# A change to a kernel

A Trainium2 kernel in Tile for eight cores. Each change is traced through the code before it is run; then its result is given, and at the end why.

## The inputs

From the reference program:

~~~python
D_MODEL = 2048
BATCH = 1
SEQ = 256
DEPTH = 2
GRID_W = 64
CTX_LEN = 256
HEAD_DIM = 128
BLOCK = 128
ROPE_THETA = 10000.0
EPS = 1e-6
NEG_INF = -1e30
A_HEADS = 8
A_KV_HEADS = 2
A_GROUP = A_HEADS // A_KV_HEADS
WINDOW = 128
A_WIDTH = A_HEADS * HEAD_DIM
A_KV = A_KV_HEADS * HEAD_DIM
B_WIDTH = 1024
HYENA_ORDER = 2
HYENA_BANDS = 16
HYENA_EMB = 1 + 2 * HYENA_BANDS
HYENA_HID = 64
SHORT_CONV = 3
DECAY_TARGET = 1e-2
DECAY_MAX = abs(math.log(DECAY_TARGET)) / 0.3
DECAY_MIN = abs(math.log(DECAY_TARGET)) / 1.5
C_HEADS = 8
C_KV_HEADS = 2
C_GROUP = C_HEADS // C_KV_HEADS
C_WIDTH = C_HEADS * HEAD_DIM
C_KV = C_KV_HEADS * HEAD_DIM
M_HEADS = 8
Q_LORA = 512
KV_LORA = 256
NOPE_DIM = 128
ROPE_DIM = 64
V_DIM = 128
QK_DIM = NOPE_DIM + ROPE_DIM
M_WIDTH = M_HEADS * V_DIM
BRANCH = A_WIDTH + B_WIDTH
EVEN_SPLIT = (A_WIDTH, A_KV, A_KV, 3 * B_WIDTH, BRANCH)
ODD_SPLIT = (C_WIDTH, C_KV, C_KV, Q_LORA, KV_LORA, ROPE_DIM, BRANCH)
EVEN_IN = sum(EVEN_SPLIT)
~~~

The reference program's inputs, by name, type and shape, before any split over the cores:

~~~text
x: bfloat16 [1, 256, 2048]
c: bfloat16 [1, 2048]
ctx: bfloat16 [1, 256, 2048]
c_ctx: bfloat16 [2048]
ada_w: bfloat16 [2, 2048, 6144]
ada_b: bfloat16 [2, 6144]
norm_g: bfloat16 [2, 2048]
w_out: bfloat16 [2, 2048, 2048]
ev_w_in: bfloat16 [1, 2048, 6656]
ev_qn_g: bfloat16 [1, 128]
ev_kn_g: bfloat16 [1, 128]
ev_sink: bfloat16 [1, 8]
ev_conv_w: bfloat16 [1, 3, 3072]
ev_conv_b: bfloat16 [1, 3072]
hy_w1: bfloat16 [1, 33, 64]
hy_b1: bfloat16 [1, 64]
hy_f1: bfloat16 [1, 64]
hy_w2: bfloat16 [1, 64, 64]
hy_b2: bfloat16 [1, 64]
hy_f2: bfloat16 [1, 64]
hy_w3: bfloat16 [1, 64, 4096]
hy_bias: bfloat16 [1, 2, 1024]
od_w_in: bfloat16 [1, 2048, 4416]
od_qn_g: bfloat16 [1, 128]
od_kn_g: bfloat16 [1, 128]
od_cq_g: bfloat16 [1, 512]
od_ckv_g: bfloat16 [1, 256]
od_wuq: bfloat16 [1, 512, 1536]
od_wukv: bfloat16 [1, 256, 2048]
od_mq_g: bfloat16 [1, 192]
od_mk_g: bfloat16 [1, 192]
~~~

## The kernel

This version passes the check below. Parts that the changes do not touch are left out, as marked.

~~~python
import math
import numpy as np
import ml_dtypes
import concourse.bass as bass
from concourse import mybir
BF = mybir.dt.bfloat16
F32 = mybir.dt.float32
FR = mybir.dt.float32r
ALU = mybir.AluOpType
ACT = mybir.ActivationFunctionType
AX = mybir.AxisListType
CB = ("core_a", "core_b", "hbm")
G8 = [list(range(8))]
EPS = 1e-6
L = 256
def input_shard_spec():
    return {
        "w_out": (None, None, CB),
        "od_wuq": (None, None, CB),
        "od_wukv": (None, None, CB),
        "ev_sink": (None, CB),
    }
def _tables():
    t = {}
    def rope(n_rot):
        pos = np.arange(L)
        row, col = (pos // 64).astype(np.float32), (pos % 64).astype(np.float32)
        nf = n_rot // 4
        inv = (10000.0 ** (-np.arange(nf, dtype=np.float32) / nf)).astype(np.float32)
        ang = np.concatenate([row[:, None] * inv, col[:, None] * inv], -1).astype(np.float32)
        c, s = np.cos(ang).T, np.sin(ang).T
        return np.stack([np.concatenate([c, c], 0), np.concatenate([s, s], 0)], 1).astype(np.float32)
# ... lines 33 to 37 left out
    t["rope128x"] = rx
    def perm(n):
        h = n // 2
        p = np.zeros((n, n), np.float32)
        for d in range(h):
            p[d, d + h] = -1.0
            p[d + h, d] = 1.0
        return p.T.copy()
# ... lines 46 to 74 left out
def kernel(tc, ins, outs):
    nc = tc.nc
    V, S, P, T, DQ = nc.vector, nc.scalar, nc.gpsimd, nc.tensor, nc.sync
    pid = nc.partition_id()
    tabs = {k: nc.inline_tensor(v, name="tab_" + k) for k, v in _tables().items()}
    ds = bass.ds
    import contextlib
    es = contextlib.ExitStack()
    with es:
        cp = es.enter_context(tc.sbuf_pool(name="cp", bufs=1))
        wp = es.enter_context(tc.sbuf_pool(name="wp", bufs=1))
        phase = [None, None]
        def next_phase(name):
            if phase[0] is not None:
                phase[0].__exit__(None, None, None)
            phase[0] = tc.sbuf_pool(name=name, bufs=1, reuse_waits="tile") if name else None
            if name:
                phase[1] = phase[0].__enter__()
        next_phase("p1")
        accp = es.enter_context(tc.psum_pool(name="accp", bufs=4))
        up = es.enter_context(tc.psum_pool(name="up", bufs=1))
        mp = es.enter_context(tc.psum_pool(name="mp", bufs=2))
        def acc(shape=(128, 512), dt=F32):
            return accp.tile(list(shape), dt, name="acc", tag="acc")
        def misc(shape=(128, 512), dt=F32):
            return mp.tile(list(shape), dt, name="misc", tag="misc")
        def mm(out, lhsT, rhs, start, stop):
            T.matmul(out, lhsT, rhs, start=start, stop=stop)
        def tmp(shape, dt, tag, bufs=None):
            return phase[1].tile(list(shape), dt, name=tag, tag=tag, bufs=bufs)
        I32 = mybir.dt.int32
        def rsqrt(dst, src, scale, n, p=128, its=2):
            x = tmp((128, n), F32, f"rsx{n}", 2)[0:p]
            V.tensor_scalar(x, src, scale, EPS, op0=ALU.mult, op1=ALU.add)
            i = tmp((128, n), I32, f"rsi{n}", 2)[0:p]
            V.tensor_scalar(i, x.bitcast(I32), 1, None, op0=ALU.logical_shift_right)
            V.tensor_scalar(dst.bitcast(I32), i, -1.0, float(0x5F3759DF), op0=ALU.mult, op1=ALU.add)
            V.tensor_scalar(x, x, -0.5, None, op0=ALU.mult)
            a = tmp((128, n), F32, f"rsa{n}", 2)[0:p]
            for _ in range(its):
                V.tensor_tensor(a, dst, x, op=ALU.mult)
                V.tensor_tensor(a, a, dst, op=ALU.mult)
                V.scalar_tensor_tensor(dst, a, 1.5, dst, op0=ALU.add, op1=ALU.mult)
        def gathers(items):
            with tc.collective(replica_groups=G8, shared_outs=[d for d, _ in items], sems=len(items)) as cc:
                for i, (d, s) in enumerate(items):
                    cc.remote_dma_broadcast_einops(d, s, remote_sem=cc.sems[i], repeat="R p f -> S p R f")
                for i, (d, s) in enumerate(items):
                    cc.wait_inc(cc.sems[i], 16, acquire=[d])
        EN = mybir.EngineType
        man = tc.manual_schedule(engines={EN.SP, EN.PE, EN.DVE, EN.Activation})
        man.__enter__()
        kvh = pid // 4
        tb = pid % 4
        def after(dst, src):
            DQ.dma_start(out=dst[0:1, 0, 0:2], in_=src[0:1, 0, 0:2])
        hv = cp.tile([4, 64], BF, name="hv")
# ... lines 132 to 134 left out
        S.dma_start(out=hw2[:], in_=ins["hy_w2"][0])
        zf = tmp((33, 256), F32, "zf")
        S.dma_start(out=zf[:], in_=tabs["zfeat"][:, :])
        hw1 = tmp((33, 64), BF, "hw1")
        S.dma_start(out=hw1[:], in_=ins["hy_w1"][0])
        xo = tmp((128, 4, 256), BF, "xo")
        for s, nm in enumerate(("x", "ctx")):
            DQ.dma_start(out=xo[:, 2 * s:2 * s + 2, :], in_=ins[nm][0].rearrange("(a p) n -> p a n", p=128)[:, :, ds(pid * 256, 256)])
        ident = cp.tile([128, 128], F32, name="ident")
        DQ.dma_start(out=ident[:], in_=tabs["ident"][:, :])
        adaw = {}
        def load_ada(l, part, hold=False):
            w = wp.tile([128, 16, 256], BF, name=f"ada{l}{part}", tag="ada", bufs=2)
            if hold:
                V.tensor_copy(w[0:1, 0, 0:4], ss[0:1, :])
            DQ.dma_start(out=w[:], in_=ins["ada_w"][l].rearrange("(k p) n -> p k n", p=128)[:, :, ds(pid * 256 + part * 2048, 256)])
            adaw[l, part] = w
        vb = cp.tile([32, 128], BF, name="vb")
        V.memset(vb[:], 0.0)
        ones_m = cp.tile([128, 128], F32, name="ones_m")
        V.memset(ones_m[:], 1.0)
        ones128 = cp.tile([128, 128], FR, name="ones128")
        V.tensor_scalar(ones128[:], ones_m[:], 1.0 / 128, None, op0=ALU.mult)
        ones1 = cp.tile([128, 128], FR, name="ones1")
        V.tensor_copy(ones1[:], ones_m[:])
        onesb = cp.tile([128, 128], BF, name="onesb")
        V.memset(onesb[:], 1.0)
        ss = cp.tile([128, 4], F32, name="ss")
# ... lines 163 to 165 left out
        identb = cp.tile([128, 128], BF, name="identb")
        crow = cp.tile([32, 128], BF, name="crow")
        P.dma_start(out=crow[0:16, :], in_=ins["c"][0].rearrange("(k p) -> k p", p=128))
        P.dma_start(out=crow[16:32, :], in_=ins["c_ctx"][:].rearrange("(k p) -> k p", p=128))
        va = cp.tile([8, 256], BF, name="va")
# ... lines 171 to 174 left out
        def vrow(name, src, n, w=128):
            r = sum(x[1] for x in rows.values())
            rows[name] = (r, n)
            DQ.dma_start(out=vb[r:r + n, 0:w], in_=src)
        wev = ins["ev_w_in"][0].rearrange("(k p) n -> p k n", p=128)
        W0 = {}
        def w4(name, shape=(128, 16, 128)):
            return wp.tile(list(shape), BF, name=name, tag="w4", bufs=6)
        def load_w0(name, off, hold=None):
            w = w4("w0" + name)
            if hold is not None:
                after(w, hold)
            DQ.dma_start(out=w[:], in_=wev[:, :, ds(off, 128)])
            W0[name] = w
        HYO = 1536
# ... lines 190 to 209 left out
        U0 = {(c, hl): wp.tile([128, 8, 512], BF, name=f"U0{c}{hl}", tag="u0" + "abcd"[2 * c + hl]) for c in range(2) for hl in range(2)}
        wod = ins["od_w_in"][0].rearrange("(k p) n -> p k n", p=128)
        w1a = [wp.tile([128, 4, 1024], BF, name=f"w1a{i}") for i in range(2)]
        def load_w1a(i):
            if i > 1:
                w1a.append(wp.tile([128, 4, 1024], BF, name=f"w1a{i}", tag=f"ob{i - 2}"))
            DQ.dma_start(out=w1a[i][:], in_=wod[:, 4 * i:4 * i + 4, 1024:2048])
# ... lines 217 to 237 left out
        R = {"wo0": []}
        dft = wp.tile([128, 2, 512], FR, name="dft", tag="dft")
        idft = wp.tile([128, 4, 256], FR, name="idft", tag="idft")
        r128x = cp.tile([128, 2, 128], F32, name="r128x")
        perm = cp.tile([128, 128], F32, name="perm")
        r128 = cp.tile([128, 2, 256], F32, name="r128")
        sink = cp.tile([128, 1], BF, name="sink")
        mask = cp.tile([128, 2, 256], BF, name="mask")
        def stat_gather(ssl, name):
            SG = cp.tile([128, 8, 4], F32, name="SG" + name)
            gathers([(SG[:], ssl)])
            tot = cp.tile([128, 4], F32, name="tot" + name)
            V.tensor_reduce(tot[:], SG[:].rearrange("p r i -> p i r"), axis=AX.X, op=ALU.add)
            r = cp.tile([128, 4], F32, name="rst" + name)
            rsqrt(r[:], tot[:], 1.0 / 2048, 4)
            return r
        def rows_bc(r, n=4, out=None):
            pb = out if out is not None else misc((128, 512))
            for i in range(n):
                dh = tmp((128, 128), BF, "rdh", 4)
                S.activation(dh[:], identb[:], ACT.Copy, scale=r[:, i:i + 1])
                dl = tmp((128, 128), BF, "rdl", 4)
                V.scalar_tensor_tensor(dl[:], identb[:], r[:, i:i + 1], dh[:], op0=ALU.mult, op1=ALU.subtract)
                mm(pb[:, i * 128:(i + 1) * 128], onesb[:], dh[:], True, False)
                mm(pb[:, i * 128:(i + 1) * 128], onesb[:], dl[:], False, True)
            return pb
# ... lines 264 to 268 left out
        scb = cp.tile([128, 2, 2, 16], BF, name="scb")
        V.tensor_copy(scb[:, 0].rearrange("p s k -> p (s k)"), cs[:])
        V.tensor_tensor(scb[:, 1].rearrange("p s k -> p (s k)"), cs[:], scb[:, 0].rearrange("p s k -> p (s k)"), op=ALU.subtract)
        xown = cp.tile([128, 2, 512], BF, name="xown")
# ... lines 273 to 276 left out
        V.tensor_copy(xown[:], pxo[:])
        pva = misc((128, 2, 8), BF)
        for c in range(2):
            T.transpose(pva[:, c, :], va[:, c * 128:(c + 1) * 128], identb[0:8, 0:8])
        vaT = cp.tile([128, 2, 8], F32, name="vaT")
        V.tensor_copy(vaT[:], pva[:])
        phv = misc((64, 4), BF)
        T.transpose(phv[:], hv[:], identb[0:4, 0:4])
        hvT = cp.tile([64, 4], F32, name="hvT")
# ... lines 286 to 291 left out
        def ada(l, part):
            pa = misc((128, 2, 2, 2))
            for c in range(2):
                for k in range(16):
                    mm(pa[:, c], adaw[l, part][:, k, c * 128:(c + 1) * 128], scb[:, :, :, k], k == 0, k == 15)
            s = tmp((128, 2, 2), F32, "adas", 2)
            r = cp.tile([128, 2, 2], F32, name=f"adar{l}{part}")
            S.copy(s[:], pa[:, :, 1, :])
            for c in range(2):
                V.scalar_tensor_tensor(r[:, c, :], pa[:, c, 0, :], vaT[:, c, 3 * l + part:3 * l + part + 1], s[:, c, :], op0=ALU.add, op1=ALU.add)
            if part == 1:
                for c in range(2):
                    V.tensor_scalar(r[:, c, :], r[:, c, :], 1.0, vaT[:, c, 6 + l:7 + l], op0=ALU.add, op1=ALU.mult)
            adar[l, part] = r
        rst = stat_gather(ss[:], "0")
        prb = rows_bc(rst, out=acc())
        ada(0, 1)
        xn = tmp((128, 2, 512), F32, "xn")
# ... lines 310 to 318 left out
        for c in range(2):
            for hl in range(2):
                us[c, hl] = tmp((128, 512), BF, f"us{c}{hl}")
            for s in range(2):
                sl = slice(s * 256, s * 256 + 256)
                S.activation(us[c, 0][:, sl], xa[:, c, sl], ACT.Identity, bias=adar[0, 0][:, c, s:s + 1])
            for s in range(2):
                sl = slice(s * 256, s * 256 + 256)
                V.scalar_tensor_tensor(us[c, 1][:, sl], xa[:, c, sl], adar[0, 0][:, c, s:s + 1], us[c, 0][:, sl], op0=ALU.add, op1=ALU.subtract)
        gathers([(U0[c, hl][:], us[c, hl][:]) for c in range(2) for hl in range(2)])
        w0tail()
        wo0 = R["wo0"]
        TWO_PI = 2 * math.pi
        C1 = 6.28125
        C2 = float(np.float32(TWO_PI - C1))
        C3 = TWO_PI - C1 - C2
        MAGIC = 12582912.0
        def sin_layer(ps, bi, fi):
            a = tmp((64, 256), F32, "sina")
            V.tensor_scalar(a[:], ps, hvT[:, bi:bi + 1], hvT[:, fi:fi + 1], op0=ALU.add, op1=ALU.mult)
            n = tmp((64, 256), F32, "sinn")
            V.tensor_scalar(n[:], a[:], 1.0 / TWO_PI, MAGIC, op0=ALU.mult, op1=ALU.add)
            V.tensor_scalar(n[:], n[:], MAGIC, None, op0=ALU.subtract)
            for cc_ in (C1, C2, C3):
                V.scalar_tensor_tensor(a[:], n[:], -cc_, a[:], op0=ALU.mult, op1=ALU.add)
            V.tensor_scalar(a[:], a[:], 3.1415925, -3.1415925, op0=ALU.min, op1=ALU.max)
            h = tmp((64, 256), F32, "sinh", 2)
            S.activation(h[:], a[:], ACT.Sin)
            return h
        PIECES = [(c, hl) for c in range(2) for hl in range(2)]
        def piece(ps, nm, pi, last=3, first=0):
            c, hl = PIECES[pi]
            for R in range(8):
                mm(ps[:], W0[nm][:, 2 * R + c, :], U0[c, hl][:, R, :], pi == first and R == 0, pi == last and R == 7)
        p1 = misc((64, 256))
        mm(p1[:], hw1f[:], zf[:], True, True)
        h1 = sin_layer(p1[:], 0, 1)
        pz, px1, px2, pgb = acc(), acc(), acc(), acc()
        piece(pz, "z", 0)
        p2 = misc((64, 256))
        mm(p2[:], hw2f[:], h1[:], True, True)
        piece(px1, "x1", 0)
        h2 = sin_layer(p2[:], 2, 3)
        h2h = tmp((64, 2, 256), BF, "h2h")
        V.tensor_copy(h2h[:, 0, :], h2[:])
        V.tensor_tensor(h2h[:, 1, :], h2[:], h2h[:, 0, :], op=ALU.subtract)
        piece(pz, "z", 1)
        piece(px1, "x1", 1)
        sd = tmp((128, 2, 2, 2, 128), FR, "sd")
        hab = tmp((128, 2, 2, 2, 128), FR, "hab")
        for c in range(2):
            ph = misc((128, 4, 128))
            for h in range(2):
                mm(ph[:], h2h[:, h, c * 128:(c + 1) * 128], hw3[:], h == 0, h == 1)
# ... lines 373 to 376 left out
            S.activation(hab[:, c], hd[:], ACT.Abs)
            V.tensor_tensor(sd[:, c, 0], hd[:, :, 0, :], hd[:, :, 1, :], op=ALU.add)
            V.tensor_tensor(sd[:, c, 1], hd[:, :, 0, :], hd[:, :, 1, :], op=ALU.subtract)
        piece(pz, "z", 2)
        piece(px1, "x1", 2)
        pn = misc((128, 2, 2, 128))
        for c in range(2):
            mm(pn[:], ones1[:], hab[:, c], c == 0, c == 1)
        hn = tmp((128, 2, 2, 128), F32, "hn")
        S.copy(hn[:], pn[:])
        hin = tmp((128, 2, 128), F32, "hin")
        V.tensor_tensor(hin[:], hn[:, :, 0, :], hn[:, :, 1, :], op=ALU.add)
        V.reciprocal(hin[:], hin[:])
        piece(pz, "z", 3)
        piece(px1, "x1", 3)
        pvb = misc((128, 32), BF)
        T.transpose(pvb[:], vb[:], identb[0:32, 0:32])
        vbT = cp.tile([128, 32], F32, name="vbT")
        V.tensor_copy(vbT[:], pvb[:])
        def vec(name, i=0, n=128):
            c = rows[name][0] + i
            return vbT[0:n, c:c + 1]
        piece(px2, "x2", 0)
        pk = up.tile([128, 4, 2, 128], F32, name="pk", tag="u")
        for ft in range(4):
            for c in range(2):
                mm(pk[:, ft], dft[:, c, ft * 128:(ft + 1) * 128], sd[:, c, 0 if ft < 2 else 1], c == 0, c == 1)
        pny = misc((128, 2, 128))
        for c in range(2):
            mm(pny[:], dft[:, c, 256:384], sd[:, c, 0], c == 0, c == 1)
        KA = cp.tile([128, 2, 2, 128], F32, name="KA")
        KB = cp.tile([128, 2, 2, 128], F32, name="KB")
        KD = cp.tile([128, 2, 2, 128], F32, name="KD")
        for ft in range(2):
            V.tensor_tensor(KA[:, ft], pk[:, ft], hin[:], op=ALU.mult)
            V.tensor_tensor(KB[:, ft], pk[:, 2 + ft], hin[:], op=ALU.mult)
        V.memset(KB[0:1, 0], 0.0)
        S.copy(KD[:], KA[:])
        V.tensor_tensor(KD[0:1, 0], pny[0:1], hin[0:1], op=ALU.mult)
        next_phase("p2")
        def conv3(ps, si):
            taps = [vec("cw", 3 * j + si) for j in range(3)]
            o = tmp((128, 2, 256), F32, f"cv{si}")
            pv = ps[:].rearrange("p (s t) -> p s t", s=2)
            S.activation(o[:], pv, ACT.Identity, scale=taps[1], bias=vec("cb", si))
            V.scalar_tensor_tensor(o[:, :, 1:256], pv[:, :, 0:255], taps[0], o[:, :, 1:256], op0=ALU.mult, op1=ALU.add)
            V.scalar_tensor_tensor(o[:, :, 0:255], pv[:, :, 1:256], taps[2], o[:, :, 0:255], op0=ALU.mult, op1=ALU.add)
            return o
        def lc_tr(zt):
            pzt = misc((128, 2, 2, 128))
            for c in range(2):
                for s in range(2):
                    T.transpose(pzt[:, c, s, :], zt[:, s, c * 128:(c + 1) * 128], ident[:])
            zT = tmp((128, 2, 256), FR, "zT")
            S.copy(zT[:], pzt[:].rearrange("p c s n -> p c (s n)"))
            return zT
        def lc_dft(zT, order):
            pu = up.tile([128, 4, 2, 128], F32, name="pu", tag="u")
            for ft in range(4):
                for c in range(2):
                    mm(pu[:, ft], dft[:, c, ft * 128:(ft + 1) * 128], zT[:, c], c == 0, c == 1)
            Y = tmp((128, 4, 2, 128), FR, "Y")
            bc = lambda K: K[:, :, order:order + 1, :].to_broadcast([128, 2, 2, 128])
            m1 = tmp((128, 2, 2, 128), F32, "m1")
            m2 = tmp((128, 2, 2, 128), F32, "m2")
            V.tensor_tensor(m1[:], pu[:, 0:2], bc(KA), op=ALU.mult)
            V.tensor_tensor(m2[:], pu[:, 2:4], bc(KB), op=ALU.mult)
            V.tensor_tensor(Y[:, 0:2], m1[:], m2[:], op=ALU.subtract)
            m3 = tmp((128, 2, 2, 128), F32, "m1")
            m4 = tmp((128, 2, 2, 128), F32, "m2")
            V.tensor_tensor(m3[:], pu[:, 2:4], bc(KD), op=ALU.mult)
            V.tensor_tensor(m4[:], pu[:, 0:2], bc(KB), op=ALU.mult)
            V.tensor_tensor(Y[:, 2:4], m3[:], m4[:], op=ALU.add)
            return Y
        def lc_inv(Y, zt, order, xm, zname):
            py = misc((128, 2, 256))
            for s in range(2):
                for fc in range(4):
                    mm(py[:, s], Y[:, fc, s, :], idft[:, fc, :], fc == 0, fc == 3)
            zn = tmp((128, 2, 256), F32, zname)
            V.scalar_tensor_tensor(zn[:], zt[:], vec("hb", order), py[:], op0=ALU.mult, op1=ALU.add)
            V.tensor_tensor(zn[:], zn[:], xm, op=ALU.mult)
            return zn
        def tokss(ps, n, d, r_name, its=2):
            sq = tmp((128, 512), FR, "sq")
            S.activation(sq[0:d, 0:n], ps, ACT.Square)
            pss = misc((128, 4, 2))
            for i in range(n // 128):
                mm(pss[:, i, :], sq[0:d, i * 128:(i + 1) * 128], ones1[0:d, 0:2], True, True)
            r = tmp((128, 4), F32, r_name)
            rsqrt(r[:, 0:n // 128], pss[:, 0:n // 128, 0], 1.0 / d, n // 128, its=its)
            return r
        def gained(ps, g, n, d=128):
            o = tmp((128, 512), F32, "hq", 2)
            S.activation(o[0:d, 0:n], ps, ACT.Copy, scale=g)
            return o
        def headnorm(ps, g, n, d=128):
            r = tokss(ps, n, d, "hnr")
            o = gained(ps, g, n, d)
            pb = rows_bc(r, n // 128)
            V.tensor_tensor(o[0:d, 0:n], o[0:d, 0:n], pb[0:d, 0:n], op=ALU.mult)
            return o
        def rope(o, n, tab, pm, d=128):
            pr = misc((128, 512))
            mm(pr[0:d, 0:n], pm, o[0:d, 0:n], True, True)
            m = tmp((128, 256), F32, "ropem")
            V.tensor_tensor(m[0:d, 0:n], pr[0:d, 0:n], tab[:, 1, :], op=ALU.mult)
            m2 = tmp((128, 256), F32, "ropem2")
            V.tensor_tensor(m2[0:d, 0:n], o[0:d, 0:n], tab[:, 0, :], op=ALU.mult)
            V.tensor_tensor(o[0:d, 0:n], m2[0:d, 0:n], m[0:d, 0:n], op=ALU.add)
        def split(dst, src):
            S.copy(dst[0], src)
            V.tensor_tensor(dst[1], src, dst[0], op=ALU.subtract)
        def gate(ps, n=512, tag="gate"):
            th = tmp((128, n), F32, "gth")
            S.activation(th[:, 0:n], ps, ACT.Tanh, scale=0.5)
            g = tmp((128, n), F32, tag)
            V.scalar_tensor_tensor(g[:, 0:n], th[:, 0:n], 1.0, ps, op0=ALU.add, op1=ALU.mult)
            return g
        z = conv3(pz, 2)
        x1 = conv3(px1, 0)
        piece(px2, "x2", 1)
        zT = lc_tr(z)
        piece(px2, "x2", 2)
        Y = lc_dft(zT, 0)
        piece(px2, "x2", 3)
        piece(pgb, "gb", 0)
        x2 = conv3(px2, 1)
        z2 = lc_inv(Y, z, 0, x1[:], "z2")
        piece(pgb, "gb", 1)
        zT = lc_tr(z2)
        piece(pgb, "gb", 2)
        Y = lc_dft(zT, 1)
        piece(pgb, "gb", 3)
        gb = gate(pgb[:], tag="gateb")
        xg = tmp((128, 2, 256), F32, "xg")
        V.scalar_tensor_tensor(xg[:].rearrange("p s t -> p (s t)"), x2[:].rearrange("p s t -> p (s t)"), 0.5, gb[:], op0=ALU.mult, op1=ALU.mult)
        pq = acc()
        piece(pq, "q", 0)
        piece(pq, "q", 1)
        ob = lc_inv(Y, z2, 1, xg[:], "cv0")
        obhl = [tmp((128, 512), BF, f"obhl{i}") for i in range(2)]
        split((obhl[0][:], obhl[1][:]), ob[:].rearrange("p s t -> p (s t)"))
        piece(pq, "q", 2)
        piece(pq, "q", 3)
        qsc = cp.tile([128, 4], F32, name="qsc")
        V.tensor_scalar(qsc[:, 0:1], vec("eq"), 128 ** -0.5, None, op0=ALU.mult)
        V.tensor_scalar(qsc[:, 1:2], vec("oq"), 128 ** -0.5, None, op0=ALU.mult)
        V.tensor_scalar(qsc[:, 2:3], vec("mqn"), 192 ** -0.5, None, op0=ALU.mult)
        V.tensor_scalar(qsc[:, 3:4], vec("mqr"), 192 ** -0.5, None, op0=ALU.mult)
        nsk = cp.tile([128, 2], F32, name="nsk")
        V.tensor_copy(nsk[:, 0:1], sink[:])
        V.tensor_scalar(nsk[:, 1:2], nsk[:, 0:1], -1.0, None, op0=ALU.mult)
        pkk = acc((128, 128))
        pvo = acc((128, 128))
        for i, (c, hl) in enumerate(PIECES):
            for R in range(8):
                mm(pkk[:], W0["k"][:, 2 * R + c, :], U0[c, hl][:, R, ds(tb * 128, 128)], i == 0 and R == 0, i == 3 and R == 7)
        sqq = tmp((128, 512), FR, "sq")
        S.activation(sqq[:], pq[:], ACT.Square)
        qn = gained(pq[:], qsc[:, 0:1], 512)
        sqk = tmp((128, 128), FR, "sqk")
        S.activation(sqk[:], pkk[:], ACT.Square)
        kn = gained(pkk[:], vec("ek"), 128)
        for c in range(2):
            for R in range(8):
                mm(pvo[:], U0[c, 0][:, R, ds(tb * 128, 128)], W0["v"][:, 2 * R + c, :], c == 0 and R == 0, c == 1 and R == 7)
        pssq = misc((128, 5, 2))
        for i in range(4):
            mm(pssq[:, i, :], sqq[:, i * 128:(i + 1) * 128], ones1[:, 0:2], True, True)
        mm(pssq[:, 4, :], sqk[:], ones1[:, 0:2], True, True)
        r5 = tmp((128, 5), F32, "r5")
        rsqrt(r5[:], pssq[:, :, 0], 1.0 / 128, 5)
        rq0 = r5
        pga = acc()
        piece(pga, "ga", 0, 2)
        prk = rows_bc(r5[:, 4:5], 1)
        V.tensor_tensor(kn[:, 0:128], kn[:, 0:128], prk[:, 0:128], op=ALU.mult)
        piece(pga, "ga", 2, 2)
        kvs = tmp((128, 384), BF, "kvs")
        S.copy(kvs[:, 256:384], pvo[:])
        rope(kn, 128, r128x, perm[:])
        split((kvs[:, 0:128], kvs[:, 128:256]), kn[:, 0:128])
        OB = [wp.tile([128, 8, 512], BF, name=f"OB{i}", tag=f"ob{i}") for i in range(2)]
        gathers([(OB[i][:], obhl[i][:]) for i in range(2)])
        KVG0 = wp.tile([128, 8, 384], BF, name="KVG0", tag="oa")
        gathers([(KVG0[:], kvs[:])])
        rope(qn, 256, r128, perm[:])
        qhl = tmp((128, 2, 512), BF, "qhl")
        split((qhl[:, 0, :], qhl[:, 1, :]), qn[:])
        ga = gate(pga[:], tag="gatea")
        ada(0, 2)
        ada(1, 1)
        load_ada(1, 0)
        load_ada(1, 2)
        khl = tmp((128, 2, 512), BF, "khl")
        v0 = tmp((128, 4, 128), BF, "v0")
        for h in range(2):
            V.tensor_copy(khl[:, h, :].rearrange("p (r t) -> p r t", r=4), KVG0[:, ds(kvh * 4, 4), h * 128:(h + 1) * 128])
        V.tensor_copy(v0[:], KVG0[:, ds(kvh * 4, 4), 256:384])
        PASS = ((0, 0), (0, 1), (1, 0))
        def softmax(ps, nk, nr, r, snk=None):
            m = tmp((128, 1), F32, "sm_m", 4)
            V.tensor_reduce(m[:], ps[:, 0:nk], axis=AX.X, op=ALU.max)
            nm = tmp((128, 1), F32, "sm_nm", 4)
            if snk is not None:
                V.tensor_scalar(nm[:], m[:], nr, snk[:, 1:2], op0=ALU.mult, op1=ALU.min)
            else:
                V.tensor_scalar(nm[:], m[:], nr, None, op0=ALU.mult)
            e = tmp((128, 512), BF, "sm_e", 3)
            zs = tmp((128, 2), F32, "sm_z", 4)
            S.activation(e[:, 0:nk], ps[:, 0:nk], ACT.Exp, bias=nm[:], scale=r, accum_out=zs[:, 0:1])
            if snk is not None:
                S.activation(zs[:, 1:2], snk[:, 0:1], ACT.Exp, bias=nm[:])
                V.tensor_tensor(zs[:, 0:1], zs[:, 0:1], zs[:, 1:2], op=ALU.add)
            rz = tmp((128, 1), F32, "sm_rz", 4)
            V.reciprocal(rz[:], zs[:, 0:1])
            dg = tmp((128, 128), BF, "sm_dg", 3)
            V.tensor_scalar(dg[:], identb[:], rz[:], 0.5, op0=ALU.mult, op1=ALU.mult)
            return e, dg
        def av(e, dg, nk, oT, q0, vch):
            pp = misc((128, 512))
            n = nk // 128
            for c in range(n):
                mm(pp[:, c * 128:(c + 1) * 128], e[:, c * 128:(c + 1) * 128], dg[:], True, True)
            pT = tmp((128, 512), BF, "sm_pT", 2)
            V.tensor_copy(pT[:, 0:nk], pp[:, 0:nk])
            for c in range(n):
                mm(oT[:, q0:q0 + 128], vch(c), pT[:, c * 128:(c + 1) * 128], c == 0, c == n - 1)
        nrq0 = tmp((128, 4), F32, "nrq0")
        V.tensor_scalar(nrq0[:], rq0[:, 0:4], -1.0, None, op0=ALU.mult)
        pup = up.tile([128, 2, 512], F32, name="pup", tag="u")
        def score0(qt):
            lat = qt < 2
            nk, k0 = (512, 0) if lat else (256, 256)
            ps = pup[:, qt % 2, :]
            for n_, (a, b) in enumerate(PASS):
                mm(ps[:, 0:nk], qhl[:, a, qt * 128:(qt + 1) * 128], khl[:, b, k0:512], n_ == 0, n_ == 2 and not lat)
            if lat:
                mm(ps[:, 0:256], identb[:], mask[:, qt, :], False, True)
            return nk, softmax(ps, nk, nrq0[:, qt:qt + 1], rq0[:, qt:qt + 1], nsk)
        def av0(st, qt):
            nk, (e, dg) = st
            av(e, dg, nk, po, qt * 128, (lambda c: v0[:, c, :]) if qt < 2 else (lambda c: v0[:, 2 + c, :]))
        pys = [acc(), acc()]
        def wout0(c, ob_, w, first, last):
            for R in range(8):
                mm(pys[c][:], w[:, R, c * 128:(c + 1) * 128], ob_[:, R, :], first and R == 0, last and R == 7)
        po = acc()
        st = [score0(0), score0(1)]
        wout0(0, OB[0], wo0[1], True, False)
        av0(st[0], 0)
        st.append(score0(2))
        av0(st[1], 1)
        st.append(score0(3))
        wout0(1, OB[0], wo0[1], True, False)
        av0(st[2], 2)
        av0(st[3], 3)
        oa = tmp((128, 512), BF, "oa")
        V.tensor_tensor(oa[:], po[:], ga[:], op=ALU.mult)
        OA = wp.tile([128, 8, 512], BF, name="OA", tag="oa")
        gathers([(OA[:], oa[:])])
        wout0(0, OB[1], wo0[1], False, False)
        wout0(1, OB[1], wo0[1], False, False)
        w1r = wp.tile([128, 16, 320], BF, name="w1r", tag="w1r")
        after(w1r, OB[1])
        DQ.dma_start(out=w1r[:], in_=wod[:, :, 2048:2368])
        load_w1a(2)
        load_w1a(3)
        wuq = wp.tile([128, 4, 192], BF, name="wuq")
        DQ.dma_start(out=wuq[:], in_=ins["od_wuq"][0].rearrange("(k p) n -> p k n", p=128))
        wukv = wp.tile([128, 2, 256], BF, name="wukv")
        DQ.dma_start(out=wukv[:], in_=ins["od_wukv"][0].rearrange("(k p) n -> p k n", p=128))
        perm64 = cp.tile([64, 64], F32, name="perm64")
        DQ.dma_start(out=perm64[:], in_=tabs["perm64"][:, :])
        r128o = cp.tile([128, 2, 32], F32, name="r128o")
        DQ.dma_start(out=r128o[:], in_=tabs["rope128"][:, :, ds(pid * 32, 32)])
        r64o = cp.tile([64, 2, 32], F32, name="r64o")
        DQ.dma_start(out=r64o[:], in_=tabs["rope64"][:, :, ds(pid * 32, 32)])
        ada(1, 0)
        ada(1, 2)
        next_phase("p3")
        hs = wp.tile([128, 2, 512], F32, name="hs", tag="ada", bufs=2)
        sq1 = wp.tile([128, 2, 512], FR, name="sq1", tag="idft")
        ha = wp.tile([128, 2, 512], F32, name="ha", tag="ada", bufs=2)
        for c in range(2):
            wout0(c, OA, wo0[0], False, True)
            for s in range(2):
                sl = slice(s * 256, s * 256 + 256)
                V.scalar_tensor_tensor(hs[:, c, sl], pys[c][:, sl], adar[0, 2][:, c, s:s + 1], xown[:, c, sl], op0=ALU.mult, op1=ALU.add)
                S.activation(sq1[:, c, sl], hs[:, c, sl], ACT.Square)
        pss = misc((128, 4, 2))
        for i in range(4):
            for c in range(2):
                mm(pss[:, i, :], sq1[:, c, i * 128:(i + 1) * 128], ones1[:, 0:2], c == 0, c == 1)
        ss1 = cp.tile([128, 4], F32, name="ss1")
        V.tensor_copy(ss1[:], pss[:, :, 0])
        for c in range(2):
            for s in range(2):
                sl = slice(s * 256, s * 256 + 256)
                S.activation(ha[:, c, sl], hs[:, c, sl], ACT.Copy, scale=adar[1, 1][:, c, s:s + 1])
        rst1 = stat_gather(ss1[:], "1")
        rb1 = rows_bc(rst1, 4, out=acc())
        ut = tmp((128, 8, 2, 2, 2, 32), BF, "ut")
        ul = [tmp((128, 2, 256), BF, f"ul{i}") for i in range(2)]
        for c in range(2):
            V.tensor_tensor(ha[:, c, :], ha[:, c, :], rb1[:], op=ALU.mult)
            for s in range(2):
                src = ha[:, c, s * 256:s * 256 + 256].rearrange("p (S t) -> p S t", S=8)
                b = adar[1, 0][:, c, s:s + 1]
                S.activation(ut[:, :, c, 0, s, :], src, ACT.Identity, bias=b)
                V.scalar_tensor_tensor(ut[:, :, c, 1, s, :], src, b, ut[:, :, c, 0, s, :], op0=ALU.add, op1=ALU.subtract)
        for c in range(2):
            S.copy(ul[0][:, c, :].rearrange("p (S t) -> p S t", S=8), ut[:, :, c, 0, 0, :])
            V.tensor_copy(ul[1][:, c, :].rearrange("p (S t) -> p S t", S=8), ut[:, :, c, 1, 0, :])
        Utok = wp.tile([128, 8, 256], BF, name="Utok", tag="dft")
        UG = [wp.tile([128, 8, 512], BF, name=f"UG{i}", tag="u0" + "ca"[i]) for i in range(2)]
        with tc.collective(replica_groups=G8, shared_outs=[Utok[:], UG[0][:], UG[1][:]], sems=3) as cc:
            cc.remote_dma_broadcast_einops(Utok[:], ut[:].rearrange("p S c h s t -> p S (c h s t)"), remote_sem=cc.sems[0], rearrange="R p S f -> S p R f")
            for i in range(2):
                cc.remote_dma_broadcast_einops(UG[i][:], ul[i][:].rearrange("p c t -> p (c t)"), remote_sem=cc.sems[1 + i], repeat="R p f -> S p R f")
            cc.wait_inc(cc.sems[0], 16, acquire=[Utok[:]])
            for i in range(2):
                cc.wait_inc(cc.sems[1 + i], 16, acquire=[UG[i][:]])
        w1q = w4("w1q")
        after(w1q, Utok)
        DQ.dma_start(out=w1q[:], in_=wod[:, :, ds(pid * 128, 128)])
        w1g = [w4(f"w1g{h}") for h in range(2)]
        for h in range(2):
            after(w1g[h], Utok)
            DQ.dma_start(out=w1g[h][:], in_=wod[:, :, ds(pid * 128 + 2368 + 1024 * h, 128)])
        r64 = cp.tile([64, 2, 256], F32, name="r64")
        DQ.dma_start(out=r64[0:1, 0, 0:1].bitcast(BF), in_=W0["v"][0:1, 0, 0:2])
        DQ.dma_start(out=r64[:], in_=tabs["rope64"][:, :, :])
        wo1 = [w4(f"wo1{i}", (128, 8, 256)) for i in range(2)]
# ... lines 712 to 736 left out
        UT = Utok[:].rearrange("p r (c h x) -> p r c h x", c=2, h=2)
# ... lines 738 to 752 left out
        lat_hl = lambda R, c: UT[:, R, c, :, 0:32]
        def multinorm(tiles, gs, n, d, scale):
            pss = misc((128, 64))
            for i, o in enumerate(tiles):
                sq = tmp((128, 64), FR, "msq", 4)
                S.activation(sq[0:d, 0:n], o[0:d, 0:n], ACT.Square)
                mm(pss[:, 0:n], ones128[0:d, :], sq[0:d, 0:n], i == 0, i == len(tiles) - 1)
            r = tmp((128, 64), F32, "mr", 2)
            rsqrt(r[:, 0:n], pss[:, 0:n], scale, n)
            for o, g in zip(tiles, gs):
                V.scalar_tensor_tensor(o[0:d, 0:n], o[0:d, 0:n], g, r[0:d, 0:n], op0=ALU.mult, op1=ALU.mult)
# ... lines 764 to 773 left out
        KVa = wp.tile([128, 8, 512], BF, name="KVa", tag="u0b")
# ... lines 775 to 785 left out
        KVb = wp.tile([128, 8, 512], BF, name="KVb", tag="u0d")
# ... lines 787 to 797 left out
        def mqg(a, h):
            o = 256 + 64 * a + 32 * h
            return KVa[:, :, o:o + 32]
        def mkvg(a, h):
            o = 128 * a + 64 * h
            return KVa[:, :, o:o + 64]
        def krg(h):
            return KVb[0:64, :, 384 + 64 * h:448 + 64 * h]
# ... lines 806 to 842 left out
        KG = KVb[:, :, 0:256].rearrange("p r (a f) -> p r a f", a=2)
        V.tensor_copy(k1[:].rearrange("p h r t -> p r h t"), KG[:, :, ds(kvh, 1), :].rearrange("p r o (h t) -> p r (o h) t", h=2))
        v1T = tmp((128, 8, 64), BF, "v1T")
        VG = KVb[:, :, 256:384].rearrange("p r (a t) -> p r a t", a=2)
# ... lines 847 to 853 left out
        V.tensor_scalar(nrq1[:, 0:2], rq1[:, 0:2], -1.0, None, op0=ALU.mult)
        def score_c(qt):
            qs = slice(qt * 128, (qt + 1) * 128)
            ps = acc()
            for n_, (a, b) in enumerate(PASS):
                mm(ps[:], q1hl[:, a, qs], k1[:, b].rearrange("p r t -> p (r t)"), n_ == 0, n_ == 2)
            return softmax(ps, 512, nrq1[:, qt:qt + 1], rq1[:, qt:qt + 1])
        def score_m(qt):
            qs = slice(qt * 128, (qt + 1) * 128)
            ps = acc()
            for n_, (a, b) in enumerate(PASS):
                mm(ps[:], qmnhl[:, a, qs], kmnhl[:, b, :], n_ == 0, False)
            for n_, (a, b) in enumerate(PASS):
                mm(ps[:], qmrhl[:, a, qs], krg(b), False, n_ == 2)
            return softmax(ps, 512, -1.0, 1.0)
        o1 = [tmp((128, 256), BF, f"o1{i}") for i in range(2)]
        OG = [wp.tile([128, 8, 256], BF, name=f"OG{i}", tag=("oa", "idft")[i]) for i in range(2)]
        st = [score_c(0), score_c(1)]
        po1 = acc()
        for qt in range(2):
# ... lines 874 to 877 left out
        for qt in range(2):
# ... lines 879 to 891 left out
        FO = [wp.tile([128, 8, 256], BF, name=f"FO{a}", tag="u0" + "ca"[a]) for a in range(2)]
# ... lines 893 to 897 left out
~~~

## The check

Each version is built for the chip and then run in the instruction-level simulator with its race detector on. The run must end, and the outputs must be finite and agree with the reference within bounds. A version can fail by a data race, a semaphore race, a deadlock, NaN or inf, wrong values, a read of memory that it has not written, or a refusal by the build. The simulator fills memory that was never written with NaN and refuses most reads of bytes that still belong to an earlier tile. Tile gives a tile its slot at its first write; tiles of one tag take their slots in the order in which the code first writes them, while other ready work may be reordered; a deadlock over slots is found when the kernel is built.

## Change 1, to the kernel above

~~~diff
--- before.py
+++ after.py
@@ -345,6 +345,8 @@
             h = tmp((64, 256), F32, "sinh", 2)
             S.activation(h[:], a[:], ACT.Sin)
             return h
+        def utile():
+            return [up.tile([128, 2, 2, 128], F32, name=f"u{i}", tag=f"u{i}") for i in range(2)]
         PIECES = [(c, hl) for c in range(2) for hl in range(2)]
         def piece(ps, nm, pi, last=3, first=0):
             c, hl = PIECES[pi]
@@ -396,11 +398,20 @@
         def vec(name, i=0, n=128):
             c = rows[name][0] + i
             return vbT[0:n, c:c + 1]
+        def conv3(ps, si, o=None):
+            taps = [vec("cw", 3 * j + si) for j in range(3)]
+            o = o if o is not None else tmp((128, 2, 256), F32, f"cv{si}")
+            pv = ps[:].rearrange("p (s t) -> p s t", s=2)
+            S.activation(o[:], pv, ACT.Identity, scale=taps[1], bias=vec("cb", si))
+            V.scalar_tensor_tensor(o[:, :, 1:256], pv[:, :, 0:255], taps[0], o[:, :, 1:256], op0=ALU.mult, op1=ALU.add)
+            V.scalar_tensor_tensor(o[:, :, 0:255], pv[:, :, 1:256], taps[2], o[:, :, 0:255], op0=ALU.mult, op1=ALU.add)
+            return o
+        z = conv3(pz, 2, wp.tile([128, 2, 256], F32, name="cvz", tag="oa"))
         piece(px2, "x2", 0)
-        pk = up.tile([128, 4, 2, 128], F32, name="pk", tag="u")
+        pk = utile()
         for ft in range(4):
             for c in range(2):
-                mm(pk[:, ft], dft[:, c, ft * 128:(ft + 1) * 128], sd[:, c, 0 if ft < 2 else 1], c == 0, c == 1)
+                mm(pk[ft // 2][:, ft % 2], dft[:, c, ft * 128:(ft + 1) * 128], sd[:, c, 0 if ft < 2 else 1], c == 0, c == 1)
         pny = misc((128, 2, 128))
         for c in range(2):
             mm(pny[:], dft[:, c, 256:384], sd[:, c, 0], c == 0, c == 1)
@@ -408,20 +419,12 @@
         KB = cp.tile([128, 2, 2, 128], F32, name="KB")
         KD = cp.tile([128, 2, 2, 128], F32, name="KD")
         for ft in range(2):
-            V.tensor_tensor(KA[:, ft], pk[:, ft], hin[:], op=ALU.mult)
-            V.tensor_tensor(KB[:, ft], pk[:, 2 + ft], hin[:], op=ALU.mult)
+            V.tensor_tensor(KA[:, ft], pk[0][:, ft], hin[:], op=ALU.mult)
+            V.tensor_tensor(KB[:, ft], pk[1][:, ft], hin[:], op=ALU.mult)
         V.memset(KB[0:1, 0], 0.0)
         S.copy(KD[:], KA[:])
         V.tensor_tensor(KD[0:1, 0], pny[0:1], hin[0:1], op=ALU.mult)
         next_phase("p2")
-        def conv3(ps, si):
-            taps = [vec("cw", 3 * j + si) for j in range(3)]
-            o = tmp((128, 2, 256), F32, f"cv{si}")
-            pv = ps[:].rearrange("p (s t) -> p s t", s=2)
-            S.activation(o[:], pv, ACT.Identity, scale=taps[1], bias=vec("cb", si))
-            V.scalar_tensor_tensor(o[:, :, 1:256], pv[:, :, 0:255], taps[0], o[:, :, 1:256], op0=ALU.mult, op1=ALU.add)
-            V.scalar_tensor_tensor(o[:, :, 0:255], pv[:, :, 1:256], taps[2], o[:, :, 0:255], op0=ALU.mult, op1=ALU.add)
-            return o
         def lc_tr(zt):
             pzt = misc((128, 2, 2, 128))
             for c in range(2):
@@ -431,21 +434,21 @@
             S.copy(zT[:], pzt[:].rearrange("p c s n -> p c (s n)"))
             return zT
         def lc_dft(zT, order):
-            pu = up.tile([128, 4, 2, 128], F32, name="pu", tag="u")
+            pu = utile()
             for ft in range(4):
                 for c in range(2):
-                    mm(pu[:, ft], dft[:, c, ft * 128:(ft + 1) * 128], zT[:, c], c == 0, c == 1)
+                    mm(pu[ft // 2][:, ft % 2], dft[:, c, ft * 128:(ft + 1) * 128], zT[:, c], c == 0, c == 1)
             Y = tmp((128, 4, 2, 128), FR, "Y")
             bc = lambda K: K[:, :, order:order + 1, :].to_broadcast([128, 2, 2, 128])
             m1 = tmp((128, 2, 2, 128), F32, "m1")
             m2 = tmp((128, 2, 2, 128), F32, "m2")
-            V.tensor_tensor(m1[:], pu[:, 0:2], bc(KA), op=ALU.mult)
-            V.tensor_tensor(m2[:], pu[:, 2:4], bc(KB), op=ALU.mult)
+            V.tensor_tensor(m1[:], pu[0][:], bc(KA), op=ALU.mult)
+            V.tensor_tensor(m2[:], pu[1][:], bc(KB), op=ALU.mult)
             V.tensor_tensor(Y[:, 0:2], m1[:], m2[:], op=ALU.subtract)
             m3 = tmp((128, 2, 2, 128), F32, "m1")
             m4 = tmp((128, 2, 2, 128), F32, "m2")
-            V.tensor_tensor(m3[:], pu[:, 2:4], bc(KD), op=ALU.mult)
-            V.tensor_tensor(m4[:], pu[:, 0:2], bc(KB), op=ALU.mult)
+            V.tensor_tensor(m3[:], pu[1][:], bc(KD), op=ALU.mult)
+            V.tensor_tensor(m4[:], pu[0][:], bc(KB), op=ALU.mult)
             V.tensor_tensor(Y[:, 2:4], m3[:], m4[:], op=ALU.add)
             return Y
         def lc_inv(Y, zt, order, xm, zname):
@@ -493,7 +496,6 @@
             g = tmp((128, n), F32, tag)
             V.scalar_tensor_tensor(g[:, 0:n], th[:, 0:n], 1.0, ps, op0=ALU.add, op1=ALU.mult)
             return g
-        z = conv3(pz, 2)
         x1 = conv3(px1, 0)
         piece(px2, "x2", 1)
         zT = lc_tr(z)
@@ -511,13 +513,37 @@
         gb = gate(pgb[:], tag="gateb")
         xg = tmp((128, 2, 256), F32, "xg")
         V.scalar_tensor_tensor(xg[:].rearrange("p s t -> p (s t)"), x2[:].rearrange("p s t -> p (s t)"), 0.5, gb[:], op0=ALU.mult, op1=ALU.mult)
+        pkk = acc((128, 128))
+        pvo = acc((128, 128))
+        for i, (c, hl) in enumerate(PIECES):
+            for R in range(8):
+                mm(pkk[:], W0["k"][:, 2 * R + c, :], U0[c, hl][:, R, ds(tb * 128, 128)], i == 0 and R == 0, i == 3 and R == 7)
+        sqk = tmp((128, 128), FR, "sqk")
+        S.activation(sqk[:], pkk[:], ACT.Square)
+        kn = gained(pkk[:], vec("ek"), 128)
+        for c in range(2):
+            for R in range(8):
+                mm(pvo[:], U0[c, 0][:, R, ds(tb * 128, 128)], W0["v"][:, 2 * R + c, :], c == 0 and R == 0, c == 1 and R == 7)
+        kvs = tmp((128, 384), BF, "kvs")
+        S.copy(kvs[:, 256:384], pvo[:])
+        ob = lc_inv(Y, z2, 1, xg[:], "cv0")
+        obhl = [tmp((128, 512), BF, f"obhl{i}") for i in range(2)]
+        split((obhl[0][:], obhl[1][:]), ob[:].rearrange("p s t -> p (s t)"))
+        OB = [wp.tile([128, 8, 512], BF, name=f"OB{i}", tag=f"ob{i}") for i in range(2)]
+        KVG0 = wp.tile([128, 8, 384], BF, name="KVG0", tag="oa")
+        gathers([(OB[0][:], obhl[0][:]), (OB[1][:], obhl[1][:]), (KVG0[:], kvs[:])])
+        pssk = misc((128, 2))
+        mm(pssk[:], sqk[:], ones1[:, 0:2], True, True)
+        rk = tmp((128, 1), F32, "rk")
+        rsqrt(rk[:], pssk[:, 0:1], 1.0 / 128, 1)
         pq = acc()
         piece(pq, "q", 0)
         piece(pq, "q", 1)
-        ob = lc_inv(Y, z2, 1, xg[:], "cv0")
-        obhl = [tmp((128, 512), BF, f"obhl{i}") for i in range(2)]
-        split((obhl[0][:], obhl[1][:]), ob[:].rearrange("p s t -> p (s t)"))
+        prk = rows_bc(rk, 1)
+        V.tensor_tensor(kn[:, 0:128], kn[:, 0:128], prk[:, 0:128], op=ALU.mult)
         piece(pq, "q", 2)
+        rope(kn, 128, r128x, perm[:])
+        split((kvs[:, 0:128], kvs[:, 128:256]), kn[:, 0:128])
         piece(pq, "q", 3)
         qsc = cp.tile([128, 4], F32, name="qsc")
         V.tensor_scalar(qsc[:, 0:1], vec("eq"), 128 ** -0.5, None, op0=ALU.mult)
@@ -527,43 +553,20 @@
         nsk = cp.tile([128, 2], F32, name="nsk")
         V.tensor_copy(nsk[:, 0:1], sink[:])
         V.tensor_scalar(nsk[:, 1:2], nsk[:, 0:1], -1.0, None, op0=ALU.mult)
-        pkk = acc((128, 128))
-        pvo = acc((128, 128))
-        for i, (c, hl) in enumerate(PIECES):
-            for R in range(8):
-                mm(pkk[:], W0["k"][:, 2 * R + c, :], U0[c, hl][:, R, ds(tb * 128, 128)], i == 0 and R == 0, i == 3 and R == 7)
+        qn = gained(pq[:], qsc[:, 0:1], 512)
         sqq = tmp((128, 512), FR, "sq")
         S.activation(sqq[:], pq[:], ACT.Square)
-        qn = gained(pq[:], qsc[:, 0:1], 512)
-        sqk = tmp((128, 128), FR, "sqk")
-        S.activation(sqk[:], pkk[:], ACT.Square)
-        kn = gained(pkk[:], vec("ek"), 128)
-        for c in range(2):
-            for R in range(8):
-                mm(pvo[:], U0[c, 0][:, R, ds(tb * 128, 128)], W0["v"][:, 2 * R + c, :], c == 0 and R == 0, c == 1 and R == 7)
-        pssq = misc((128, 5, 2))
-        for i in range(4):
-            mm(pssq[:, i, :], sqq[:, i * 128:(i + 1) * 128], ones1[:, 0:2], True, True)
-        mm(pssq[:, 4, :], sqk[:], ones1[:, 0:2], True, True)
-        r5 = tmp((128, 5), F32, "r5")
-        rsqrt(r5[:], pssq[:, :, 0], 1.0 / 128, 5)
-        rq0 = r5
         pga = acc()
         piece(pga, "ga", 0, 2)
-        prk = rows_bc(r5[:, 4:5], 1)
-        V.tensor_tensor(kn[:, 0:128], kn[:, 0:128], prk[:, 0:128], op=ALU.mult)
-        piece(pga, "ga", 2, 2)
-        kvs = tmp((128, 384), BF, "kvs")
-        S.copy(kvs[:, 256:384], pvo[:])
-        rope(kn, 128, r128x, perm[:])
-        split((kvs[:, 0:128], kvs[:, 128:256]), kn[:, 0:128])
-        OB = [wp.tile([128, 8, 512], BF, name=f"OB{i}", tag=f"ob{i}") for i in range(2)]
-        gathers([(OB[i][:], obhl[i][:]) for i in range(2)])
-        KVG0 = wp.tile([128, 8, 384], BF, name="KVG0", tag="oa")
-        gathers([(KVG0[:], kvs[:])])
         rope(qn, 256, r128, perm[:])
         qhl = tmp((128, 2, 512), BF, "qhl")
         split((qhl[:, 0, :], qhl[:, 1, :]), qn[:])
+        pssq = misc((128, 4, 2))
+        for i in range(4):
+            mm(pssq[:, i, :], sqq[:, i * 128:(i + 1) * 128], ones1[:, 0:2], True, True)
+        rq0 = tmp((128, 4), F32, "rq0")
+        rsqrt(rq0[:], pssq[:, :, 0], 1.0 / 128, 4)
+        piece(pga, "ga", 2, 2)
         ga = gate(pga[:], tag="gatea")
         ada(0, 2)
         ada(1, 1)
@@ -575,7 +578,7 @@
             V.tensor_copy(khl[:, h, :].rearrange("p (r t) -> p r t", r=4), KVG0[:, ds(kvh * 4, 4), h * 128:(h + 1) * 128])
         V.tensor_copy(v0[:], KVG0[:, ds(kvh * 4, 4), 256:384])
         PASS = ((0, 0), (0, 1), (1, 0))
-        def softmax(ps, nk, nr, r, snk=None):
+        def sm_max(ps, nk, nr, snk=None):
             m = tmp((128, 1), F32, "sm_m", 4)
             V.tensor_reduce(m[:], ps[:, 0:nk], axis=AX.X, op=ALU.max)
             nm = tmp((128, 1), F32, "sm_nm", 4)
@@ -583,17 +586,25 @@
                 V.tensor_scalar(nm[:], m[:], nr, snk[:, 1:2], op0=ALU.mult, op1=ALU.min)
             else:
                 V.tensor_scalar(nm[:], m[:], nr, None, op0=ALU.mult)
+            return nm
+        def sm_exp(ps, nk, nm, r, snk=None):
             e = tmp((128, 512), BF, "sm_e", 3)
             zs = tmp((128, 2), F32, "sm_z", 4)
             S.activation(e[:, 0:nk], ps[:, 0:nk], ACT.Exp, bias=nm[:], scale=r, accum_out=zs[:, 0:1])
             if snk is not None:
                 S.activation(zs[:, 1:2], snk[:, 0:1], ACT.Exp, bias=nm[:])
+            return e, zs
+        def sm_diag(zs, snk=None):
+            if snk is not None:
                 V.tensor_tensor(zs[:, 0:1], zs[:, 0:1], zs[:, 1:2], op=ALU.add)
             rz = tmp((128, 1), F32, "sm_rz", 4)
             V.reciprocal(rz[:], zs[:, 0:1])
-            dg = tmp((128, 128), BF, "sm_dg", 3)
+            dg = tmp((128, 128), BF, "sm_dg", 4)
             V.tensor_scalar(dg[:], identb[:], rz[:], 0.5, op0=ALU.mult, op1=ALU.mult)
-            return e, dg
+            return dg
+        def softmax(ps, nk, nr, r, snk=None):
+            e, zs = sm_exp(ps, nk, sm_max(ps, nk, nr, snk), r, snk)
+            return e, sm_diag(zs, snk)
         def av(e, dg, nk, oT, q0, vch):
             pp = misc((128, 512))
             n = nk // 128
@@ -605,38 +616,52 @@
                 mm(oT[:, q0:q0 + 128], vch(c), pT[:, c * 128:(c + 1) * 128], c == 0, c == n - 1)
         nrq0 = tmp((128, 4), F32, "nrq0")
         V.tensor_scalar(nrq0[:], rq0[:, 0:4], -1.0, None, op0=ALU.mult)
-        pup = up.tile([128, 2, 512], F32, name="pup", tag="u")
         def score0(qt):
             lat = qt < 2
             nk, k0 = (512, 0) if lat else (256, 256)
-            ps = pup[:, qt % 2, :]
+            ps = up.tile([128, 512], F32, name="ps", tag=f"u{qt % 2}") if qt != 2 else acc()
             for n_, (a, b) in enumerate(PASS):
                 mm(ps[:, 0:nk], qhl[:, a, qt * 128:(qt + 1) * 128], khl[:, b, k0:512], n_ == 0, n_ == 2 and not lat)
             if lat:
                 mm(ps[:, 0:256], identb[:], mask[:, qt, :], False, True)
-            return nk, softmax(ps, nk, nrq0[:, qt:qt + 1], rq0[:, qt:qt + 1], nsk)
-        def av0(st, qt):
-            nk, (e, dg) = st
-            av(e, dg, nk, po, qt * 128, (lambda c: v0[:, c, :]) if qt < 2 else (lambda c: v0[:, 2 + c, :]))
+            return ps
+        NK0 = (512, 512, 256, 256)
+        def max0(ps, qt):
+            return sm_max(ps, NK0[qt], nrq0[:, qt:qt + 1], nsk)
+        def exp0(ps, nm, qt):
+            return sm_exp(ps, NK0[qt], nm, rq0[:, qt:qt + 1], nsk)
+        def av0(e, dg, qt):
+            av(e, dg, NK0[qt], po, qt * 128, (lambda c: v0[:, c, :]) if qt < 2 else (lambda c: v0[:, 2 + c, :]))
         pys = [acc(), acc()]
         def wout0(c, ob_, w, first, last):
             for R in range(8):
                 mm(pys[c][:], w[:, R, c * 128:(c + 1) * 128], ob_[:, R, :], first and R == 0, last and R == 7)
+        sp = [score0(0), score0(1), score0(2)]
         po = acc()
-        st = [score0(0), score0(1)]
+        nms = [max0(sp[0], 0)]
+        ez = [exp0(sp[0], nms[0], 0)]
+        nms.append(max0(sp[1], 1))
+        ez.append(exp0(sp[1], nms[1], 1))
+        dg0 = sm_diag(ez[0][1], nsk)
         wout0(0, OB[0], wo0[1], True, False)
-        av0(st[0], 0)
-        st.append(score0(2))
-        av0(st[1], 1)
-        st.append(score0(3))
+        sp.append(score0(3))
+        nms.append(max0(sp[2], 2))
+        ez.append(exp0(sp[2], nms[2], 2))
+        av0(ez[0][0], dg0, 0)
+        dg1 = sm_diag(ez[1][1], nsk)
+        nms.append(max0(sp[3], 3))
+        ez.append(exp0(sp[3], nms[3], 3))
         wout0(1, OB[0], wo0[1], True, False)
-        av0(st[2], 2)
-        av0(st[3], 3)
+        av0(ez[1][0], dg1, 1)
+        dg2 = sm_diag(ez[2][1], nsk)
+        wout0(0, OB[1], wo0[1], False, False)
+        av0(ez[2][0], dg2, 2)
+        dg3 = sm_diag(ez[3][1], nsk)
+        av0(ez[3][0], dg3, 3)
         oa = tmp((128, 512), BF, "oa")
         V.tensor_tensor(oa[:], po[:], ga[:], op=ALU.mult)
         OA = wp.tile([128, 8, 512], BF, name="OA", tag="oa")
         gathers([(OA[:], oa[:])])
-        wout0(0, OB[1], wo0[1], False, False)
         wout0(1, OB[1], wo0[1], False, False)
         w1r = wp.tile([128, 16, 320], BF, name="w1r", tag="w1r")
         after(w1r, OB[1])
~~~

### Trace

1. The hunks, in order.
 - `utile()` is new: two PSUM tiles of [128,2,2,128] F32, tags `u0` and `u1`, in pool `up`.
 - `conv3` moves up and gains `o`. `z` is made early, into a `wp` tile `cvz` with tag `oa`. `pk` becomes a pair of tiles.
 - KA and KB read `pk[0]` and `pk[1]`. The old `conv3` is removed.
 - `lc_dft` uses the pair. The old `z = conv3(pz, 2)` is removed.
 - `pkk`, `pvo`, `sqk`, `kn` and the v half of `kvs` move ahead of `lc_inv`. One three-item gather (OB[0], OB[1], KVG0) replaces two gathers and comes earlier. `rk` is a separate k statistic, and the k norm, rope and split are placed among the q pieces.
 - `rq0` becomes a [128,4] tile. The old k block and old gathers are removed.
 - Softmax is cut into `sm_max`, `sm_exp` and `sm_diag`, with `sm_dg` at 4 buffers.
 - Scores go to `u0`, `u1`, `acc()` and `u1`. The order of attention and of `wout0` changes.

2. PSUM size of `utile`. The old tile held 4·2·128·4 = 4096 bytes per partition, two banks under tag `u`. Each new tile holds 2·2·128·4 = 2048 bytes, one bank. So `up` still takes 2 banks, `accp` takes 4 and `mp` takes 2, which makes 8. The indices: ft = 0, 1 go to `pk[0][:, 0..1]`, and ft = 2, 3 go to `pk[1][:, 0..1]`. The old `pk[:, 2 + ft]` is now `pk[1][:, ft]`. In `lc_dft`, `pu[:, 2:4]` is now `pu[1][:]`. KA, KB and KD pair with the same halves as before. This is arithmetically identical.

3. Early `z`. Does `conv3` read anything not yet made? It calls `vec("cw", ...)` and `vec("cb", ...)`, and `vbT` is written by `V.tensor_copy(vbT[:], pvb[:])` a few lines before. `pz` is complete after `piece(pz, "z", 3)`, with stop at pi == last. The tile `cvz` is 2·256·4 = 2048 bytes. The `oa` slot must hold KVG0 at 8·384·2 = 6144 and OA at 8192, so it does not grow. The readers of `z` are `lc_tr(z)` and `lc_inv(Y, z, 0, ...)`, both written before the gather that first writes KVG0. The slot hand-over is in code order, with no cycle on these lines. Any earlier tenant of `oa` would be in lines left out.

4. Accumulator slots, 4 in `acc`. The first four are pz, px1, px2 and pgb. Then `pkk` takes a slot after `conv3(pz, 2)`, and `pvo` takes one after `x1 = conv3(px1, 0)`. `pq` follows `conv3(px2, 1)`, and `pga` follows `gate(pgb[:])`. All these releases are written earlier. `pkk` is released by `sqk` and `kn`, `pvo` by `S.copy(kvs[:, 256:384], pvo[:])`, `pq` by `qn` and `sqq`, and `pga` by `ga`. In attention, first writes come in the order score 2, `pys[0]`, `po`, `pys[1]`: four tiles for four freed slots. `po` is only named before that; its first write is in `av0(ez[0][0], dg0, 0)`. No deadlock follows.

5. Softmax tags. `score0(3)` reuses `u1`, whose tenant `sp[1]` is last read by `exp0(sp[1], nms[1], 1)`, written before. `sm_e` has 3 buffers: e3 needs e0 released, and `av0(ez[0][0], dg0, 0)` stands before `exp0(sp[3], ...)`. On PE that `av0` sits after `score0(3)`, which waits only for exp 1. On ACT, exp 2 precedes exp 3 and depends on `sp[2]`, issued long before. There is no cycle. `sm_z` has 4 buffers for 4 tiles.

6. W0 order. `W0["k"]` and `W0["v"]` are now read before `W0["q"]`. Tag `w4` has 6 slots for the weights z, x1, x2, gb, q, k, v and ga. Which weight is loaded seventh or eighth is in lines left out, so no finding rests on it.

7. The k statistic. `pssk` is (128,2) and `mm(pssk[:], sqk[:], ones1[:, 0:2], True, True)` writes both columns. `rsqrt(rk[:], pssk[:, 0:1], 1.0/128, 1)` uses 1-wide scratch tiles. `rows_bc(rk, 1)` takes `r[:, 0:1]`, legal on a tile. The vector instructions read one PSUM input each. `rq0` is written by its `rsqrt` before `nrq0` reads it.

8. The contents of `kvs`. The tile is (128, 384) BF. Who writes it before the gather? The new order is:
 `kvs = tmp((128, 384), BF, "kvs")`
 `S.copy(kvs[:, 256:384], pvo[:])`
 `gathers([(OB[0][:], obhl[0][:]), (OB[1][:], obhl[1][:]), (KVG0[:], kvs[:])])`
 and only later, after `piece(pq, "q", 2)`:
 `split((kvs[:, 0:128], kvs[:, 128:256]), kn[:, 0:128])`.
 The gather sends `kvs[:]`, all 384 columns. Columns 256..383 are written. Columns 0..255, 512 bytes on each of 128 partitions, have no writer before it under that name.

9. Can dependency tracking turn this round? Dependencies follow the traced order. The gather is traced as a reader of `kvs[:]`, so it waits for the S.copy that precedes it. The later `split` writes bytes the gather reads, so it is held behind the gather as a write after a read. The k halves therefore cannot land first. Removing the old block also removed the wait of the gather on `split`: the old code had `split(...)` directly before `gathers([(KVG0[:], kvs[:])])`. No second gather of `kvs` remains in the changed text.

10. What do the bytes hold? `kvs` lies in pool `p2`, opened by `next_phase("p2")` after `p1` closed. Its space is either left from `p1` tiles or was never written. In the first case the read is of bytes of an earlier tile, which is refused; in the second it is a read of NaN fill that was never written. Even if it ran on, `khl` copies `KVG0[:, ds(kvh * 4, 4), h * 128:(h + 1) * 128]` for h = 0, 1, exactly columns 0..255, and the scores of `score0` would carry that garbage to the output. So the fault is met at the send itself, on every core.

11. Other places, briefly. The three-item gather uses `sems=len(items)` = 3 with one wait per semaphore, the form already used with 4 items for U0. `obhl` is fully written by `split` before it. `wout0(0, OB[1], wo0[1], False, False)` keeps start on the OB[0] pass and stop on the OA pass.

12. Weighing. Steps 2 to 5, 7 and 11 close. Step 8 is a certain fault on every schedule: the gather of KVG0 reads two thirds of `kvs` before anything writes it. The build has no evident reason to stop it, and the simulator should meet the unwritten or foreign bytes at that read, before any NaN reaches an output. The forecast is a failure by a read of memory not written by that tile; NaN on the way is the nearest alternative.

Verdict before the run: it reads memory that it has not written, or goes out of bounds (chance of passing: 3 in 100).

### Result

The version read memory that it had not written, or went out of bounds.

~~~text
concourse.bass_interp.WorkerFailure: Worker process crashed during simulation: 2 (exit code 1), 5 (exit code 1), 7 (exit code 1)
Worker 2 raised RuntimeError: Attempt to read data for sbuf tensor kvs_778 (id: 123) accessed memory that's potentially conflicting with
- sd_484 (line 104, id: 92)
(The other workers' errors are in this exception's `raised`, and on stderr.)
~~~

## Trying a fix

Steps 8 to 10 found it. The refused read, `kvs_778` (id 123), is the send of `kvs[:]`; the conflicting tensor, `sd_484` (line 104, id 92), is a `p1` tile. The repair must put the k `split` before that send and keep the three-item gather.

~~~diff
--- before.py
+++ after.py
@@ -530,7 +530,4 @@
         obhl = [tmp((128, 512), BF, f"obhl{i}") for i in range(2)]
         split((obhl[0][:], obhl[1][:]), ob[:].rearrange("p s t -> p (s t)"))
-        OB = [wp.tile([128, 8, 512], BF, name=f"OB{i}", tag=f"ob{i}") for i in range(2)]
-        KVG0 = wp.tile([128, 8, 384], BF, name="KVG0", tag="oa")
-        gathers([(OB[0][:], obhl[0][:]), (OB[1][:], obhl[1][:]), (KVG0[:], kvs[:])])
         pssk = misc((128, 2))
         mm(pssk[:], sqk[:], ones1[:, 0:2], True, True)
@@ -545,4 +542,7 @@
         rope(kn, 128, r128x, perm[:])
         split((kvs[:, 0:128], kvs[:, 128:256]), kn[:, 0:128])
+        OB = [wp.tile([128, 8, 512], BF, name=f"OB{i}", tag=f"ob{i}") for i in range(2)]
+        KVG0 = wp.tile([128, 8, 384], BF, name="KVG0", tag="oa")
+        gathers([(OB[0][:], obhl[0][:]), (OB[1][:], obhl[1][:]), (KVG0[:], kvs[:])])
         piece(pq, "q", 3)
         qsc = cp.tile([128, 4], F32, name="qsc")
~~~

All 384 columns of `kvs` are written before the gather reads them: 256 to 383 by `S.copy`, 0 to 255 by `split`. Both `obhl` tiles are full as well. No tile or semaphore is added, and `khl`, `v0` and `wout0` still follow the gather. The remaining risk is a fault in the reordered attention or a left-out tenant of `oa`, `ob0` or `ob1` that the first failure hid; the printed lines show none. Chance of passing: 88 in 100.

The patched version passed the check.

The run confirms that the gather passes once `split` stands before it; the patched version was not run on a chip. The patch cures the fault and keeps the one three-item gather ahead of `piece(pq, "q", 3)`. In the code the two `OB` sends now stand after the k norm, rope and split, whose results they do not read. The words "must" and "keep the three-item gather" above are too strict: `kvs[:]` in a gather of its own after `split` would also have met the rule, as the old code did. The forecast's left-out tenants of `oa`, `ob0` and `ob1` showed no fault.

## Why change 1 failed

The deciding rule, from the check and the message: most reads of bytes that still belong to an earlier tile are refused, the send of `kvs[:]` among them. Before the change, `split` and `S.copy` both stood before the send of `kvs[:]`, so every column had passed to the tile when it was read.

A chip would be harmed too: the code sends stale bytes as keys, and `khl` takes exactly those columns of `KVG0` for the scores. Not run on a chip.

The trace in hindsight. The forecast was right. Steps 8 and 9 decided it, and both hold on the order of write and send.

Step 10 left open whether the bytes were old or never written; the message settles that some of them at least still belonged to an earlier tile.

Step 4 is false in one place: "The first four are pz, px1, px2 and pgb" passes over `prb = rows_bc(rst, out=acc())`, which takes a slot of `acc` before them. Its finding of no deadlock stands, since the patched version keeps this order. Step 9 is false in a detail: in the old code `split(...)` did not stand "directly before" `gathers([(KVG0[:], kvs[:])])`, because the `OB` tiles, their gather and the `KVG0` line came between.

Step 6 left the order of the `w4` loads open, and step 3 the earlier tenants of `oa`, since those lines are left out; the patched version, which keeps both arrangements, shows that neither stops the check. The trace named no second fault.

To carry over. When a gather is moved earlier or merged with others, list for each column range of its source tile the instruction that writes it, and check that each stands before the send.
